# A change to a kernel

A Trainium2 kernel in Tile. Each change is traced through the code before it is run; then its result is given, and at the end why.

## The inputs

From the reference program:

~~~python
D_MODEL = 1024
BATCH = 1
SEQ = 1024
DEPTH = 1
HEAD_DIM = 64
N_ATTN_HEADS = 16
D_ATTN = N_ATTN_HEADS * HEAD_DIM
N_RWKV_HEADS = D_MODEL // HEAD_DIM
D_RWKV = N_RWKV_HEADS * HEAD_DIM
ROPE_DIM = HEAD_DIM // 4
ROPE_THETA = 500000.0
DILATED_GROUPS = ((128, 1), (512, 4), (2048, 16))
BLOCK = 128
DECAY_LORA = 64
ICLR_LORA = 64
GATE_LORA = 128
D_FF = -(-8 * D_MODEL // (3 * 256)) * 256
RMS_EPS = 1e-6
GN_EPS = 64e-5
N_BRANCHES = 2
D_SHIFTED = 3 * D_RWKV + DECAY_LORA + ICLR_LORA + GATE_LORA
D_IN_PROJ = 3 * D_ATTN + D_SHIFTED + N_BRANCHES * D_MODEL
kernel_name = "hybrid_dilated_attn_rwkv7_block"
_drawn_inputs = setup_inputs
def setup_inputs(seed: int = 0) -> dict:
    key = jax.random.key(seed)
    ks = jax.random.split(key, 22)
    f32 = jnp.float32
    L = DEPTH
    def nrm(k, shape, scale):
        return jax.random.normal(k, shape, f32) * scale
    return {
        "x": nrm(ks[0], (BATCH, SEQ, D_MODEL), 1.0),
        "norm_mix_g": 1.0 + nrm(ks[1], (L, D_MODEL), 0.02),
        "w_in": nrm(ks[2], (L, D_MODEL, D_IN_PROJ), D_MODEL ** -0.5),
        "shift_mu": jax.random.uniform(ks[3], (L, D_SHIFTED), f32),
        "decay_w0": jax.random.uniform(ks[4], (L, D_RWKV), f32, -6.0, 1.0),
        "decay_w2": nrm(ks[5], (L, DECAY_LORA, D_RWKV), 0.1 * DECAY_LORA ** -0.5),
        "iclr_a0": nrm(ks[6], (L, D_RWKV), 0.1),
        "iclr_a2": nrm(ks[7], (L, ICLR_LORA, D_RWKV), 0.1 * ICLR_LORA ** -0.5),
        "gate_g2": nrm(ks[8], (L, GATE_LORA, D_RWKV), GATE_LORA ** -0.5),
        "k_k": 0.85 + nrm(ks[9], (L, D_RWKV), 0.02),
        "k_a": 1.0 + nrm(ks[10], (L, D_RWKV), 0.02),
        "r_k": nrm(ks[11], (L, N_RWKV_HEADS, HEAD_DIM), 0.1),
        "ln_x_w": 1.0 + nrm(ks[12], (L, D_RWKV), 0.02),
        "ln_x_b": nrm(ks[13], (L, D_RWKV), 0.02),
        "proj_attn": nrm(ks[14], (L, D_ATTN, D_MODEL), D_ATTN ** -0.5),
        "proj_rwkv": nrm(ks[15], (L, D_RWKV, D_MODEL), D_RWKV ** -0.5),
        "w_out": nrm(ks[16], (L, D_MODEL, D_MODEL), D_MODEL ** -0.5),
        "norm_ffn_g": 1.0 + nrm(ks[17], (L, D_MODEL), 0.02),
        "ffn_w_gate": nrm(ks[18], (L, D_MODEL, D_FF), D_MODEL ** -0.5),
        "ffn_w_up": nrm(ks[19], (L, D_MODEL, D_FF), D_MODEL ** -0.5),
        "ffn_w_down": nrm(ks[20], (L, D_FF, D_MODEL), D_FF ** -0.5),
        "norm_final_g": 1.0 + nrm(ks[21], (D_MODEL,), 0.02),
    }
def setup_inputs(seed=0):
    import zlib
    import numpy as np
    out = dict(_drawn_inputs(seed))
    spreads = {}
    factors = {'norm_mix_g': 4.18,
     'decay_w2': 64.0,
     'iclr_a0': 4.132,
     'iclr_a2': 4.331,
     'k_k': 200.0,
     'k_a': 8.0,
     'ln_x_w': 200.0,
     'ln_x_b': 200.0,
     'norm_ffn_g': 31.512,
     'norm_final_g': 20.729}
    for name, (base, spread) in spreads.items():
        noise = np.random.default_rng([zlib.crc32(name.encode()), seed]).standard_normal(out[name].shape)
        drawn = base * np.exp(spread * noise) if base else spread * noise
        out[name] = __import__('jax').numpy.asarray(drawn.astype(out[name].dtype))
    for name, factor in factors.items():
        out[name] = (out[name] * factor).astype(out[name].dtype)
    return out
~~~

## The kernel

This version passes the check below. Parts that the changes do not touch are left out, as marked.

~~~python
from contextlib import ExitStack
import numpy as np
import concourse.bass as bass
import concourse.tile as tile
from concourse import mybir
from concourse.masks import make_identity
F32 = mybir.dt.float32
F32R = mybir.dt.float32r
BF16 = mybir.dt.bfloat16
AF = mybir.ActivationFunctionType
ALU = mybir.AluOpType
PSUM = bass.MemoryType.PSUM
P = 128
S = 1024
DM = 1024
KT = DM // P
# ... lines 17 to 19 left out
HALF = 512
NF = 2816 // P
L = 64
NCH = HALF // L
# ... lines 24 to 29 left out
S1 = 0.7
SE = 0.6
PB = (4, 4)
GATES = ((0, 1, 2), {1: (3,), 3: (4,), 5: (5,), 7: (6,), 9: (7,), 11: (8,), 13: (9,), 14: (10, 11), 15: (12, 13, 14)}, {7: (15,)})
DECAY = float(np.exp(np.float64(-0.5)))
C_K, C_V, C_SH, C_LORA, C_GLO, C_GA, C_GB = 1024, 2048, 3072, 6144, 6272, 6400, 7424
def host_constants():
    half = 8
    inv = np.float32(500000.0) ** (-np.arange(half, dtype=np.float32) * np.float32(2.0 / 16))
    ang = np.arange(S, dtype=np.float32)[:, None] * inv.astype(np.float32)[None, :]
    cos, sin = np.cos(ang).astype(np.float32).T, np.sin(ang).astype(np.float32).T
    rc = np.ones((P, S), np.float32)
    rs = np.zeros((P, S), np.float32)
# ... lines 43 to 48 left out
    d = 7 * P + np.arange(P)[:, None] - np.arange(S)[None, :]
# ... lines 50 to 70 left out
VECS = [
    ("norm_mix_g", 0, 8), ("shift_mu", 8, 26), ("decay_w0", 34, 8), ("iclr_a0", 42, 8),
    ("k_k", 50, 8), ("k_a", 58, 8), ("r_k", 66, 8), ("ln_x_w", 74, 8), ("ln_x_b", 82, 8),
    ("norm_ffn_g", 90, 8),
# ... lines 75 to 80 left out
def mixed(*jobs):
    live = [[g, (e - s) / n, s + 0.5 * (e - s) / n] for g, n, s, e in jobs]
    while live:
        j = min(live, key=lambda j: j[2])
        j[2] += j[1]
        try:
            next(j[0])
        except StopIteration:
            live.remove(j)
            continue
        yield j[0]
def run(*jobs, first_only=False):
    n = jobs[0][1]
    for g in mixed(*jobs):
        if g is jobs[0][0]:
            n -= 1
            if first_only and n == 0:
                return
class K:
    def __init__(self, ctx, tc, a):
        self.ctx, self.tc, self.nc, self.a = ctx, tc, tc.nc, a
        pool = lambda n, b, **k: ctx.enter_context(tc.tile_pool(name=n, bufs=b, **k))
        self.const = pool("const", 1)
# ... lines 104 to 110 stand in the diff
        for i in range(4):
            nc.sync.dma_start(self.xt[i], a["x"][0, i * P : (i + 1) * P, :])
        self.ident = self.const.tile([P, P], F32, name="ident")
        make_identity(nc, self.ident)
        self.eps = self.const.tile([P, 2], F32, name="eps")
        nc.vector.memset(self.eps[:, 0:1], 1e-6)
        nc.vector.memset(self.eps[:, 1:2], 64e-5)
        self.vec = self.const.tile([P, NV], F32, name="vec")
        self.omu = self.const.tile([P, 26], F32, name="omu")
        self.oka = self.const.tile([P, 8], F32, name="oka")
        nc.scalar.preload_act_table_set("sqrt_and_others")
        for names, eng in ((VECS[:1], nc.sync), (VECS[1:], nc.gpsimd)):
            rows = self.wp.tile([P, P], F32, tag="wraw", name=f"rows{len(names)}", bufs=3)
            nc.vector.memset(rows, 0.0)
            for n, o, c in names:
                src = a[n].rearrange("l (c p) -> (l c) p", p=P) if n != "r_k" else a[n].rearrange(
                    "l (c x) d -> (l c) (x d)", x=2)
                eng.dma_start(rows[o : o + c, :], src)
            pt = self.psg.tile([P, HALF], F32, tag="g", name=f"pvec{len(names)}")
            nc.tensor.transpose(pt[:, :P], rows, self.ident)
            o, e = names[0][1], names[-1][1] + names[-1][2]
            nc.vector.tensor_copy(self.vec[:, o:e], pt[:, o:e])
        self.w_lora = self.weights(a["w_in"][0][:, C_LORA : C_LORA + P], "lora")
# ... lines 134 to 136 left out
        nc.vector.tensor_scalar(out=self.omu, in0=mu, scalar1=-1.0, scalar2=1.0, op0=ALU.mult, op1=ALU.add)
        ka = self.vec[:, V0["k_a"] : V0["k_a"] + 8]
        nc.vector.tensor_scalar(out=self.oka, in0=ka, scalar1=-1.0, scalar2=1.0, op0=ALU.mult, op1=ALU.add)
    def v(self, name, i):
        o = V0[name] + i
        return self.vec[:, o : o + 1]
    def rstd(self, pool, src, name):
        nc = self.nc
        junk = pool.tile([P, DM], F32, tag="nj", name=f"nj_{name}", bufs=1)
        st = pool.tile([P, 2], F32, tag="nst", name=f"nst_{name}", bufs=4)
        nc.scalar.activation(junk, src, AF.Square, accum_out=st[:, 0:1])
        nc.scalar.activation(st[:, 0:1], st[:, 0:1], AF.Sqrt, bias=self.eps[:, 0:1], scale=1.0 / DM)
        nc.vector.reciprocal(out=st[:, 1:2], in_=st[:, 0:1])
        return st[:, 1:2]
    def act(self, name, half):
        return [self.hp.tile([P, KT, HALF], F32R, tag=f"{x}{half}", name=f"{name}{x}{half}") for x in ("hi", "lo")]
    def to_features(self, xs, dst, half, gname, psum):
        nc = self.nc
        hi, lo = dst
        for f in range(KT):
            pt = psum.tile([P, HALF], F32, tag="tr", name=f"trf_{gname}_{half}_{f}")
            for j in range(4):
                nc.tensor.transpose(pt[:, j * P : (j + 1) * P], xs[j][:, f * P : (f + 1) * P], self.ident)
            g = self.v(gname, f)
            nc.scalar.activation(hi[:, f, :], pt, AF.Copy, scale=g)
            nc.vector.scalar_tensor_tensor(out=lo[:, f, :], in0=pt, scalar=g, in1=hi[:, f, :],
                                           op0=ALU.mult, op1=ALU.subtract)
    def weights(self, src, name, lo_eng=None):
        nc = self.nc
        src = src.rearrange("(k p) m -> p k m", p=P)
        out = []
        n = KT // 2
        for i in range(2):
            raw = self.wp.tile([P, n, P], F32, tag="wraw", name=f"wr_{name}_{i}", bufs=3)
            nc.sync.dma_start(raw, src[:, i * n : (i + 1) * n, :])
            whi = self.wp.tile([P, n, P], F32R, tag="whi", name=f"wh_{name}_{i}", bufs=3)
            wlo = self.wp.tile([P, n, P], F32R, tag="wlo", name=f"wl_{name}_{i}", bufs=3)
            nc.scalar.copy(whi, raw)
            (lo_eng or nc.vector).tensor_tensor(out=wlo, in0=raw, in1=whi, op=ALU.subtract)
            out += [(whi[:, k, :], wlo[:, k, :]) for k in range(n)]
        return out
    def gemm(self, w, act, half, name, psum=None):
        g = self.gemm_steps(w, act, half, name, psum)
        while True:
            try:
                next(g)
            except StopIteration as e:
                return e.value
    def gemm_steps(self, w, act, half, name, psum=None):
        nc = self.nc
        hi, lo = act[half]
        pg = (psum or self.psg).tile([P, HALF], F32, tag="g", name=f"pg_{name}_{half}")
        n = 3 * KT
        i = 0
        for k, (whi, wlo) in enumerate(w):
            for lw, rx in ((whi, hi), (whi, lo), (wlo, hi)):
                nc.tensor.matmul(pg, lw, rx[:, k, :], start=(i == 0), stop=(i == n - 1))
                i += 1
            if k % 2 == 1 and k < KT - 1:
                yield
        return pg
    def first_norm(self):
        nc, tc = self.nc, self.tc
        self.h = []
        with tc.tile_pool(name="n0", bufs=1) as pool, tc.tile_pool(name="n0p", bufs=3, space=PSUM) as ps:
            self.setup(pool)
            for half in range(2):
                xs = []
                for j in range(4):
                    i = half * 4 + j
                    xt = self.xt[i]
                    r = self.rstd(pool, xt, f"x{i}")
                    nc.vector.tensor_scalar(out=xt, in0=xt, scalar1=r, scalar2=None, op0=ALU.mult)
                    xs.append(xt)
                self.h.append(self.act("h", half))
                self.to_features(xs, self.h[half], half, "norm_mix_g", ps)
    def attention(self, oa, fill, ob, pb):
        nc, tc, a = self.nc, self.tc, self.a
        with ExitStack() as ctx:
            pool = lambda n, b, **k: ctx.enter_context(tc.tile_pool(name=n, bufs=b, reuse_waits="tile", **k))
# ... lines 217 to 229 left out
            for pr in range(NPAIR):
# ... lines 231 to 234 left out
                else:
                    rest = chain_of([self.gate_gemm(m) for m in fill.get(pr, ())] + [self.proj_rwkv(ob, pb)])
                    run((self.attn_soft(pr, oa), SOFT, 0.0, 0.4), (rest, 80, 0.0, 1.0), first_only=True)
        return rest
    def attn_gemm(self, pr):
        nc, sb, ps, h = self.nc, self.sb, self.ps, self.h
# ... lines 241 to 243 left out
        def put():
            if late:
                u, t = late.pop()
                pt = ps.tile([P, HALF], F32, tag="pt", name=f"ptv{pr}_{u}", bufs=2)
# ... lines 248 to 250 left out
                dst = vt[:, 4 * u : 4 * u + 4]
# ... lines 252 to 255 left out
        for u in range(2):
            pg = yield from self.later(self.gemm_steps(w, h, u, f"v{pr}"), put)
# ... lines 258 to 271 left out
    def attn_qk(self, pr, kind, off):
        nc, sb, h, stk = self.nc, self.sb, self.h, self.stk
        w_in = self.a["w_in"][0]
        w = self.weights(w_in[:, off + pr * P : off + (pr + 1) * P], f"{kind}{pr}", nc.gpsimd)
        for u in range(2):
            nm = f"{kind}{pr}_{u}"
            cs = slice(u * HALF, (u + 1) * HALF)
            pg = yield from self.gemm_steps(w, h, u, nm)
# ... lines 280 to 291 left out
            for hh in range(2):
                A, B = hh * HD, (1 - hh) * HD
                st = sb.tile([P, HALF], F32R, tag=f"st{kind}{hh}", name=f"st_{nm}_{hh}",
# ... lines 295 to 307 left out
        nc, sb, ps, nbias, stk = self.nc, self.sb, self.ps, self.nbias, self.stk
        nm = f"{pr}_{g}_{hh}"
# ... lines 310 to 339 left out
        nc, sb, ps = self.nc, self.sb, self.ps
        nm = f"{pr}_{g}_{hh}"
# ... lines 342 to 352 left out
                pt = ps.tile([P, HALF], F32, tag="pt", name=f"pt{nm}_{kb}", bufs=2)
# ... lines 354 to 366 left out
        A = hh * HD
# ... lines 368 to 397 left out
        nc, a, h, sb = self.nc, self.a, self.h, self.rb
# ... lines 399 to 407 left out
        for i, A in enumerate(R):
# ... lines 409 to 414 left out
        for dst, nm, c0, i, tag in ((la, "lora", C_LORA, 24, "rk"), (gl, "glo", C_GLO, 25, "tt")):
# ... lines 416 to 443 left out
                    pg = self.rp.tile([P, HALF], F32, tag=("pm", "lv", "pm", "st")[n % 4], name=f"pl{kind}{pr}_{u}",
                                      bufs=2 - n % 2)
# ... lines 446 to 455 left out
    def rwkv(self, sd, ad, gd, ob, first, fill):
        nc, tc, a = self.nc, self.tc, self.a
        with ExitStack() as ctx:
            pool = lambda n, b, **k: ctx.enter_context(tc.tile_pool(name=n, bufs=b, reuse_waits="tile", **k))
# ... lines 460 to 502 left out
        nc, a, sb = self.nc, self.a, self.rb
        h = self.h
        for kind in kinds:
# ... lines 506 to 516 left out
        c0 = C_GA + m * P
# ... lines 518 to 525 left out
        nc, sb = self.nc, self.rb
        hi = sb.tile([P, HALF], F32R, tag="hsh", name=f"hsh_{nm}", bufs=1)
        lo = sb.tile([P, HALF], F32R, tag="hsl", name=f"hsl_{nm}", bufs=1)
        nc.scalar.copy(hi, src)
        nc.vector.tensor_tensor(out=lo, in0=src, in1=hi, op=ALU.subtract)
        pss = self.rp.tile([P, HALF], F32, tag="st", name=f"pm{nm}", bufs=1)
        nc.tensor.matmul(pss, self.bones, hi, start=True, stop=False)
        nc.tensor.matmul(pss, self.bones, lo, start=False, stop=True)
        return pss
    def rsqrt(self, x, nm):
        nc, sb = self.nc, self.rb
# ... lines 537 to 539 left out
        nc.scalar.activation(y, y, AF.Exp, scale=-0.5)
# ... lines 541 to 543 left out
    def rwkv_feat(self, n, dd):
        nc, sb, ps = self.nc, self.rb, self.rp
        V, A_, T_ = nc.vector, nc.scalar, nc.tensor
        pr, u = n // 2, n % 2
        nm = f"{pr}_{u}"
        ms, cs = slice(pr * P, (pr + 1) * P), slice(u * HALF, (u + 1) * HALF)
        f = lambda tag, bufs=1, shape=None: sb.tile(shape or [P, HALF], F32, tag=tag, name=f"{tag}_{nm}", bufs=bufs)
        pm = lambda n, shape=None: ps.tile(shape or [P, HALF], F32, tag="pm", name=f"pm{n}_{nm}", bufs=2)
# ... lines 552 to 555 left out
        TT, STT, TS = V.tensor_tensor, V.scalar_tensor_tensor, V.tensor_scalar
        sd, ad = dd
        sg, at = f("sg"), f("at", 2)
        nc.sync.dma_start(sg, sd[ms, cs])
        nc.sync.dma_start(at, ad[ms, cs])
        V.tensor_tensor_scan(sg, self.reset, sg, 0.0, op0=ALU.mult, op1=ALU.add)
        pt = f("pt", 3, [P, NCH, L + 1])
# ... lines 563 to 565 left out
        A_.activation(pi, sg, AF.Exp, scale=DECAY)
# ... lines 567 to 569 left out
        A_.activation(sq, k, AF.Square, scale=col("k_k"))
# ... lines 571 to 577 left out
        A_.activation(ka, at, AF.Identity, scale=col("k_a"), bias=self.oka[:, pr : pr + 1])
        TT(out=k, in0=k, in1=ka, op=ALU.mult)
        TT(out=at, in0=at, in1=kk, op=ALU.mult)
        self.feat[n] = (pt, pi, kk, at)
        yield
    def rwkv_pre(self, n):
        nc, sb, ps = self.nc, self.rb, self.rp
        V, A_, T_ = nc.vector, nc.scalar, nc.tensor
        pr, u = n // 2, n % 2
        nm = f"{pr}_{u}"
        ms, cs = slice(pr * P, (pr + 1) * P), slice(u * HALF, (u + 1) * HALF)
        f = lambda tag, bufs=1, shape=None: sb.tile(shape or [P, HALF], F32, tag=tag, name=f"{tag}_{nm}", bufs=bufs)
        pm = lambda n, shape=None: ps.tile(shape or [P, HALF], F32, tag="pm", name=f"pm{n}_{nm}", bufs=2)
# ... lines 591 to 594 left out
        TT, STT, TS = V.tensor_tensor, V.scalar_tensor_tensor, V.tensor_scalar
        lv = lambda n, shape: ps.tile(shape, F32, tag="lv", name=f"lv{n}_{nm}", bufs=1)
        r, k = (self.xm[x, pr, u] for x in "rk")
        pt, pi, kk, at = self.feat[n]
        ab = f("ab", 2, [P, NCH, 2, 2, L])
        bk = f("bk", 1, [P, NCH, 2, L])
        for hh, A, _ in heads:
# ... lines 602 to 623 left out
        for hh, A, _ in heads:
# ... lines 625 to 640 left out
        for par, src in ((0, H0), (1, H1)):
# ... lines 642 to 653 left out
        pb = self.head_sums(rk, f"bonus_{nm}")
        TT(out=rk, in0=pb, in1=v, op=ALU.mult)
# ... lines 656 to 667 left out
        td, tdt = f("td", 1, [P, NCH, 4, 16]), f("tdt", 1, [P, NCH, 4, 16])
        for i, (dst, eng) in enumerate(((td, nc.gpsimd), (tdt, nc.vector))):
# ... lines 670 to 673 left out
        td, tdt = (t.rearrange("p c b j -> p c (b j)") for t in (td, tdt))
# ... lines 675 to 700 left out
        TT(out=tt, in0=pw, in1=tdt, op=ALU.add)
# ... lines 702 to 718 left out
    def rwkv_chain(self, n, gd, ob):
        nc, sb, ps = self.nc, self.rb, self.rp
        V, A_, T_ = nc.vector, nc.scalar, nc.tensor
        pr, u = n // 2, n % 2
        nm = f"{pr}_{u}"
        ms, cs = slice(pr * P, (pr + 1) * P), slice(u * HALF, (u + 1) * HALF)
        f = lambda tag, bufs=1, shape=None: sb.tile(shape or [P, HALF], F32, tag=tag, name=f"{tag}_{nm}", bufs=bufs)
        pm = lambda n, shape=None: ps.tile(shape or [P, HALF], F32, tag="pm", name=f"pm{n}_{nm}", bufs=2)
# ... lines 727 to 729 left out
        TT, STT, TS = V.tensor_tensor, V.scalar_tensor_tensor, V.tensor_scalar
        ab, aab, tt, sv, uv, bkt, rk, pt = (self.unit[n][x] for x in "ab aab tt sv uv bkt rk pt".split())
        gt = f("gg")
        nc.sync.dma_start(gt, gd[ms, cs])
        py = ps.tile([P, HALF], F32, tag="py", name=f"py_{nm}", bufs=1)
        cp = lambda n: ps.tile([P, HALF], F32, tag="ch", name=f"ch{n}_{nm}", bufs=1)
        for c in range(NCH):
# ... lines 737 to 742 left out
            pu = cp(f"u{c}")
# ... lines 744 to 748 left out
            if not (u == 1 and c == NCH - 1):
                nsv, ncx = (sv, c + 1) if c < NCH - 1 else (self.svs[n + 1], 0)
                s2 = f("s2", 1, [P, L])
                for hh, A, _ in heads:
                    A_.activation(s2[A], sv[A, c, hh, :], AF.Copy, scale=pt[A, c, L : L + 1])
                pd = cp(f"d{c}")
                for hh, A, _ in heads:
                    T_.matmul(pd[A, 0:L], bkt[:, c, A], uv[:, c, hh, :], start=True, stop=True)
                for hh, A, _ in heads:
                    STT(out=nsv[A, ncx, hh, :], in0=pd[A, 0:L], scalar=pt[A, c, L : L + 1], in1=s2[A],
                        op0=ALU.mult, op1=ALU.add)
            for hh, A, _ in heads:
                y = py[A, c * L : c * L + L]
                T_.matmul(y, sv[:, c, hh, :], ab[:, c, hh, 1, :], start=True, stop=False)
                T_.matmul(y, uv[A, c, hh, :], aab[A, c, 1, :], start=False, stop=True)
            yield
        sq = f("sy")
        A_.activation(sq, py, AF.Square)
        pvr = self.head_sums(sq, f"var_{nm}")
        A_.activation(sq, pvr, AF.Identity, scale=1.0 / HD, bias=self.eps[:, 1:2])
        self.rsqrt(sq, f"var_{nm}")
        TT(out=sq, in0=py, in1=sq, op=ALU.mult)
        A_.activation(sq, sq, AF.Identity, scale=col("ln_x_w"), bias=col("ln_x_b"))
        TT(out=sq, in0=sq, in1=rk, op=ALU.add)
        TT(out=sq, in0=sq, in1=gt, op=ALU.mult)
        nc.sync.dma_start(ob[ms, cs], sq)
    def load_act(self, src, halves, bufs):
        nc = self.nc
        n = 0
        for u, (hi, lo) in enumerate(halves):
            for k in range(KT):
                pool, tag, b = bufs[n % len(bufs)]
                n += 1
                raw = pool.tile([P, HALF], F32, tag=tag, name=f"or{src.tensor.name}{u}_{k}", bufs=b)
                nc.sync.dma_start(raw, src[k * P : (k + 1) * P, u * HALF : (u + 1) * HALF])
                nc.scalar.copy(hi[:, k, :], raw)
                nc.vector.tensor_tensor(out=lo[:, k, :], in0=raw, in1=hi[:, k, :], op=ALU.subtract)
                if k % 2:
                    yield
    def proj_rwkv(self, ob, pb):
        nc = self.nc
        act = [self.act("ob", u) for u in range(2)]
        yield from self.load_act(ob, act, ((self.wp, "wraw", 3), (self.sb, "rt", 2)))
        for m in range(KT):
            ms = slice(m * P, (m + 1) * P)
            w = self.weights(self.a["proj_rwkv"][0][:, ms], f"pb{m}")
            for u in range(2):
                pg = yield from self.gemm_steps(w, act, u, f"pb{m}")
                t = self.wp.tile([P, HALF], F32, tag="sh", name=f"pbt{m}_{u}", bufs=2)
                nc.vector.tensor_copy(t, pg)
                nc.sync.dma_start(pb[ms, u * HALF : (u + 1) * HALF], t)
                yield
    def merge(self, x1, oa, pb, rest):
        nc, tc, a = self.nc, self.tc, self.a
        NQ = 4
        W = DM // NQ
        wq = []
        def w_quarter(pool, q):
            hi, lo = (pool.tile([P, KT, W], F32R, tag=x, name=f"wo{x}{q}") for x in ("woh", "wol"))
            for k in range(0, KT, 2):
                raw = self.wp.tile([P, 2, W], F32, tag="wraw", name=f"wor{q}_{k}", bufs=3)
                src = a["w_out"][0][k * P : (k + 2) * P, q * W : (q + 1) * W]
                nc.sync.dma_start(raw, src.rearrange("(k p) m -> p k m", p=P))
                nc.scalar.copy(hi[:, k : k + 2, :], raw)
                nc.gpsimd.tensor_tensor(out=lo[:, k : k + 2, :], in0=raw, in1=hi[:, k : k + 2, :], op=ALU.subtract)
            wq.append((hi, lo))
        for i in range(8):
            nc.gpsimd.dma_start(x1[:, i, :], a["x"][0, i * P : (i + 1) * P, :])
        pool = lambda n, b, **k: tc.tile_pool(name=n, bufs=b, reuse_waits="tile", **k)
        with pool("woa", 1) as wa, pool("mgq", 2, space=PSUM) as ps:
            with pool("mg", 2) as sb, pool("oa", 1) as op:
                oact = [[op.tile([P, KT, HALF], F32R, name=f"oa{x}{u}") for x in ("hi", "lo")] for u in range(2)]
                for _ in chain_of([self.load_act(oa, oact, [(sb, x, 2) for x in ("sga", "sgb")]), rest]):
                    pass
                macts = [self.act("m", u) for u in range(2)]
                w_pa = lambda m: self.weights(a["proj_attn"][0][:, m * P : (m + 1) * P], f"pa{m}")
                nxt = w_pa(0)
                for m in range(KT):
                    ms = slice(m * P, (m + 1) * P)
                    w = nxt
                    if m < KT - 1:
# ... lines 830 to 832 left out
                    for u in range(2):
                        cs = slice(u * HALF, (u + 1) * HALF)
                        sa, sg = (sb.tile([P, HALF], F32, tag=x, name=f"{x}{m}_{u}") for x in ("sga", "sgb"))
                        t = self.wp.tile([P, HALF], F32, tag="sh", name=f"pbl{m}_{u}", bufs=2)
                        nc.sync.dma_start(t, pb[ms, cs])
                        nc.sync.dma_start(sg, self.gates[DM + m * P : DM + (m + 1) * P, cs])
                        nc.sync.dma_start(sa, self.gates[ms, cs])
                        nc.scalar.activation(sg, sg, AF.Sigmoid)
                        nc.scalar.activation(sa, sa, AF.Sigmoid)
                        nc.gpsimd.tensor_tensor(out=t, in0=t, in1=sg, op=ALU.mult)
                        pg = self.gemm(w, oact, u, f"pa{m}")
                        nc.vector.tensor_tensor(out=sa, in0=pg, in1=sa, op=ALU.mult)
                        nc.vector.tensor_tensor(out=sa, in0=sa, in1=t, op=ALU.add)
                        hi, lo = macts[u]
                        nc.scalar.copy(hi[:, m, :], sa)
                        nc.vector.tensor_tensor(out=lo[:, m, :], in0=sa, in1=hi[:, m, :], op=ALU.subtract)
            with pool("wob", NQ - 1) as wb:
                for q in range(1, NQ):
                    w_quarter(wb, q)
                for q, (whi, wlo) in enumerate(wq):
                    for i in range(8):
                        mhi, mlo = macts[i // 4]
                        ts_ = slice(i % 4 * P, (i % 4 + 1) * P)
                        pt = ps.tile([P, W], F32, tag="wo", name=f"wo{q}_{i}", bufs=3)
                        n = 0
                        for k in range(KT):
                            for lw, rx in ((mhi, whi), (mhi, wlo), (mlo, whi)):
                                nc.tensor.matmul(pt, lw[:, k, ts_], rx[:, k, :], start=(n == 0), stop=(n == 3 * KT - 1))
# ... lines 861 to 872 stand in the diff
                    i = half * 4 + j
# ... lines 874 to 946 stand in the diff
    k.gates = k.dram.tile([2 * DM, S], F32, name="gates")
# ... lines 948 to 956 stand in the diff
def kernel(**inputs):
    import concourse.bacc as bacc
    from concourse.bass_utils import run_bass_kernel_spmd
    nc = bacc.Bacc("TRN2", target_bir_lowering=False, num_devices=1)
    arrays, aps = {}, {}
    for name in _INS:
        arr = np.ascontiguousarray(inputs[name])
        arrays[f"in_{name}_dram"] = arr
        aps[name] = nc.dram_tensor(f"in_{name}_dram", arr.shape, mybir.dt.from_np(arr.dtype), kind="ExternalInput").ap()
    for name, arr in host_constants().items():
        arr = np.ascontiguousarray(arr)
        arrays[f"in_{name}_dram"] = arr
        aps[name] = nc.dram_tensor(f"in_{name}_dram", arr.shape, mybir.dt.from_np(arr.dtype), kind="ExternalInput").ap()
    out = nc.dram_tensor("out_0_dram", (1, S, DM), F32, kind="ExternalOutput").ap()
    with tile.TileContext(nc) as tc, ExitStack() as ctx:
        block(ctx, tc, aps, out)
    r = run_bass_kernel_spmd(nc, [arrays], core_ids=[0])
    return r.results[0]["out_0_dram"]
~~~

## The check

Each version is built for the chip and then run in the instruction-level simulator with its race detector on. The run must end, and the outputs must be finite and agree with the reference within bounds. A version can fail by a data race, a semaphore race, a deadlock, NaN or inf, wrong values, a read of memory that it has not written, or a refusal by the build. The simulator fills memory that was never written with NaN and refuses most reads of bytes that still belong to an earlier tile. Tile gives a tile its slot at its first write; tiles of one tag take their slots in the order in which the code first writes them, while other ready work may be reordered; a deadlock over slots is found when the kernel is built. The race detector takes semaphore waits and drains, with what follows from them, as order. Queue order serves between TensorE's matmuls and transposes, except in the row-tile case below; on another engine it does not order a compute instruction's write after an earlier compute instruction's read, whatever the distance. It also counts as data races, when nothing orders them, two engines on one PSUM bank and 32-partition quadrant, reads included; two matmuls from different row tiles of one tiling mode into one bank and quadrant; and two Pool instructions in which different Q7 cores both read or both write the same 16 partitions, the cores being counted from each operand's start partition. A wait on an engine's compute instruction covers its earlier compute instructions. Most reads of SBUF or PSUM bytes last written under another tensor's name are refused, padding included.

## Change 1, to the kernel above

~~~diff
--- before.py
+++ after.py
@@ -104,7 +104,8 @@
         self.wp = pool("wp", 2)
         self.dram = pool("dram", 1, space=bass.MemoryType.DRAM)
         self.hp = pool("h", 1)
-        self.psg = pool("psg", 2, space=PSUM)
+        self.psg_ctx = ExitStack()
+        self.psg = self.psg_ctx.enter_context(tc.tile_pool(name="psg", bufs=2, space=PSUM, reuse_waits="tile"))
     def setup(self, n0):
         nc, a = self.nc, self.a
         self.xt = [n0.tile([P, DM], F32, tag="xt", name=f"xt{i}", bufs=8) for i in range(8)]
@@ -861,12 +862,13 @@
                                 n += 1
                         dst = x1[:, i, q * W : (q + 1) * W]
                         nc.vector.tensor_tensor(out=dst, in0=pt, in1=dst, op=ALU.add)
-                return self.second_norm(x1)
-    def second_norm(self, x1):
+    def second_norm(self, xp, x1, sp4, s3):
         tc, nc = self.tc, self.nc
+        H = KT // 2
         acts = []
         with tc.tile_pool(name="n2", bufs=1, reuse_waits="tile") as pool, \
                 tc.tile_pool(name="n2p", bufs=3, space=PSUM, reuse_waits="tile") as ps:
+            raws = {}
             for half in range(2):
                 xs = []
                 for j in range(4):
@@ -874,73 +876,295 @@
                     r = self.rstd(pool, x1[:, i, :], f"y{i}")
                     xt = pool.tile([P, DM], F32, tag="xt", name=f"yt{i}", bufs=5)
                     nc.vector.tensor_scalar(out=xt, in0=x1[:, i, :], scalar1=r, scalar2=None, op0=ALU.mult)
+                    nc.gpsimd.dma_start(self.x1d[i * P : (i + 1) * P, :], x1[:, i, :])
                     xs.append(xt)
-                acts.append(self.act("h2", half))
-                self.to_features(xs, acts[half], half, "norm_ffn_g", ps)
-        return acts
-    def ffn(self, h2, x1, out, FC=2):
+                hi, lo = self.act("h2", half)
+                acts.append((hi, lo))
+                for f in (0, 4, 1, 5, 2, 6, 3, 7):
+                    pt = ps.tile([P, HALF], F32, tag="tr", name=f"trf_norm_ffn_g_{half}_{f}")
+                    for j in range(4):
+                        nc.tensor.transpose(pt[:, j * P : (j + 1) * P], xs[j][:, f * P : (f + 1) * P], self.ident)
+                    g = self.v("norm_ffn_g", f)
+                    raw = pool.tile([P, HALF], F32, tag=f"a{half}", name=f"a{half}_{f}", bufs=8 if half == 0 else 4)
+                    nc.vector.tensor_scalar(out=raw, in0=pt, scalar1=g, scalar2=None, op0=ALU.mult)
+                    nc.scalar.activation(hi[:, f, :], pt, AF.Copy, scale=g)
+                    nc.vector.tensor_tensor(out=lo[:, f, :], in0=raw, in1=hi[:, f, :], op=ALU.subtract)
+                    raws[half, f] = raw
+            s12 = xp.tile([P, 2, KT, HALF], F32R, tag="x1", name="s12")
+            for k in range(H):
+                a11, a12, a21, a22 = raws[0, k], raws[0, k + H], raws[1, k], raws[1, k + H]
+                s1, s2 = (pool.tile([P, HALF], F32, tag="ss", name=f"s{x}_{k}", bufs=4) for x in "12")
+                nc.gpsimd.tensor_tensor(out=s1, in0=a21, in1=a22, op=ALU.add)
+                nc.gpsimd.tensor_tensor(out=s2, in0=s1, in1=a11, op=ALU.subtract)
+                self.split(s1, s12[:, 0, k, :], s12[:, 1, k, :])
+                self.split(s2, s12[:, 0, k + H, :], s12[:, 1, k + H, :])
+                nc.gpsimd.tensor_tensor(out=a12, in0=a12, in1=s2, op=ALU.subtract)
+                self.split(a12, sp4[:, 0, k, :], sp4[:, 1, k, :])
+                nc.gpsimd.tensor_tensor(out=s3[:, k, :], in0=a11, in1=a21, op=ALU.subtract)
+        return acts, s12
+    def split(self, src, hi, lo, eng=None):
+        nc = self.nc
+        nc.scalar.copy(hi, src)
+        (eng or nc.vector).tensor_tensor(out=lo, in0=src, in1=hi, op=ALU.subtract)
+    def ffn(self, xp, x1, out):
         nc, tc, a = self.nc, self.tc, self.a
-        with tc.tile_pool(name="ff", bufs=2, reuse_waits="tile") as sb, \
-                tc.tile_pool(name="ffq", bufs=2, space=PSUM, reuse_waits="tile") as ps:
-            gf = sb.tile([P, DM], F32, name="gf", bufs=1)
-            nc.gpsimd.dma_start(gf, a["norm_final_g"].unsqueeze(0).broadcast_to([P, DM]))
-            nch = NF // FC
-            for c in range(nch):
-                fs, wd = [], []
-                for f in range(c * FC, (c + 1) * FC):
-                    fsl = slice(f * P, (f + 1) * P)
-                    eng = nc.gpsimd if f == 0 else nc.vector
-                    wg = self.weights(a["ffn_w_gate"][0][:, fsl], f"fg{f}", eng)
-                    wu = self.weights(a["ffn_w_up"][0][:, fsl], f"fu{f}", eng)
-                    fhi = sb.tile([P, S], F32R, tag="fhi", name=f"fhi{f}", bufs=2 * FC)
-                    flo = sb.tile([P, S], F32R, tag="flo", name=f"flo{f}", bufs=2 * FC)
-                    ts = []
-                    for u in range(2):
-                        pg = self.gemm(wg, h2, u, f"fg{f}")
-                        t = sb.tile([P, HALF], F32, tag="ft", name=f"ft{f}_{u}", bufs=4)
-                        nc.scalar.activation(t, pg, AF.Silu)
-                        ts.append(t)
-                    for u, t in enumerate(ts):
-                        cs = slice(u * HALF, (u + 1) * HALF)
-                        pu = self.gemm(wu, h2, u, f"fu{f}", ps)
-                        nc.vector.tensor_tensor(out=t, in0=pu, in1=t, op=ALU.mult)
-                        nc.scalar.copy(fhi[:, cs], t)
-                        nc.vector.tensor_tensor(out=flo[:, cs], in0=t, in1=fhi[:, cs], op=ALU.subtract)
-                    fs.append((fhi, flo))
-                    raw = sb.tile([P, DM], F32, tag="wdr", name=f"wdr{f}", bufs=2)
-                    nc.sync.dma_start(raw, a["ffn_w_down"][0][fsl, :])
-                    dhi = sb.tile([P, DM], F32R, tag="wdh", name=f"wdh{f}", bufs=FC + 1)
-                    dlo = sb.tile([P, DM], F32R, tag="wdl", name=f"wdl{f}", bufs=FC + 1)
-                    nc.scalar.copy(dhi, raw)
-                    nc.gpsimd.tensor_tensor(out=dlo, in0=raw, in1=dhi, op=ALU.subtract)
-                    wd.append((dhi, dlo))
-                for i in range(8):
-                    ts_ = slice(i * P, (i + 1) * P)
-                    for n in range(2):
-                        ns = slice(n * HALF, (n + 1) * HALF)
-                        pd = ps.tile([P, HALF], F32, tag="d", name=f"pd{c}_{i}_{n}", bufs=4)
-                        q = 0
-                        for (fhi, flo), (dhi, dlo) in zip(fs, wd):
-                            for lw, rx in ((fhi, dhi), (fhi, dlo), (flo, dhi)):
-                                nc.tensor.matmul(pd, lw[:, ts_], rx[:, ns], start=(q == 0), stop=(q == 3 * FC - 1))
-                                q += 1
-                        nc.vector.tensor_tensor(out=x1[:, i, ns], in0=pd, in1=x1[:, i, ns], op=ALU.add)
-                        if c == nch - 1:
-                            if n == 0:
-                                st = sb.tile([P, 3], F32, tag="zst", name=f"zst{i}", bufs=4)
-                            junk = sb.tile([P, HALF], F32, tag="zj", name=f"zj{i}_{n}", bufs=2)
-                            nc.scalar.activation(junk, x1[:, i, ns], AF.Square, accum_out=st[:, n : n + 1])
-                            if n == 0:
-                                nc.vector.tensor_scalar(out=st[:, 0:1], in0=st[:, 0:1], scalar1=1.0 / DM, scalar2=1e-6,
-                                                        op0=ALU.mult, op1=ALU.add)
-                    if c == nch - 1:
-                        nc.scalar.activation(st[:, 1:2], st[:, 1:2], AF.Sqrt, bias=st[:, 0:1], scale=1.0 / DM)
-                        nc.vector.reciprocal(out=st[:, 2:3], in_=st[:, 1:2])
-                        for n in range(2):
-                            ns = slice(n * HALF, (n + 1) * HALF)
-                            nc.vector.scalar_tensor_tensor(out=x1[:, i, ns], in0=x1[:, i, ns], scalar=st[:, 2:3],
-                                                           in1=gf[:, ns], op0=ALU.mult, op1=ALU.mult)
-                            nc.sync.dma_start(out[0, ts_, ns], x1[:, i, ns])
+        V, T_ = nc.vector, nc.tensor
+        TT = V.tensor_tensor
+        NP = NF // 2
+        H = KT // 2
+        fd = [self.dram.tile([7, P, HALF], F32, name=f"fd{j}") for j in range(NP)]
+        td = [self.dram.tile([4, P, HALF], F32, name=f"td{j}") for j in range(NP)]
+        FI = {n: i for i, n in enumerate(("A11", "S2", "A12", "S3", "S1", "A22", "S4"))}
+        pool = lambda n, b, **k: tc.tile_pool(name=n, bufs=b, reuse_waits="tile", **k)
+        with ExitStack() as ctx:
+            hs = ctx.enter_context(pool("hs", 1))
+            sp4 = hs.tile([P, 2, H, HALF], F32R, name="sp4")
+            s3 = hs.tile([P, H, HALF], F32, name="s3")
+            acts, s12 = self.second_norm(xp, x1, sp4, s3)
+            sb = ctx.enter_context(pool("ff", 1))
+            ps = ctx.enter_context(pool("ffq", 6, space=PSUM))
+            ft = lambda tag, nm, bufs: sb.tile([P, HALF], F32, tag=tag, name=nm, bufs=bufs)
+            def finish(j, f):
+                s1, s2, s3, s4 = (ft("fs", f"fs{x}_{j}", 4) for x in "1234")
+                P_ = nc.gpsimd.tensor_tensor
+                P_(out=s1, in0=f["A21"], in1=f["A22"], op=ALU.add)
+                P_(out=s2, in0=s1, in1=f["A11"], op=ALU.subtract)
+                P_(out=s3, in0=f["A11"], in1=f["A21"], op=ALU.subtract)
+                P_(out=s4, in0=f["A12"], in1=s2, op=ALU.subtract)
+                for n, t in (("A11", f["A11"]), ("A22", f["A22"]), ("A12", f["A12"]), ("S1", s1), ("S2", s2), ("S3", s3),
+                             ("S4", s4)):
+                    nc.sync.dma_start(fd[j][FI[n]], t)
+            def down_sums(j):
+                w = sb.tile([P, 2, 2, HALF], F32, tag="wr", name=f"wd{j}", bufs=4)
+                src = a["ffn_w_down"][0][2 * j * P : (2 * j + 2) * P, :]
+                nc.sync.dma_start(w, src.rearrange("(x p) (n m) -> p x n m", p=P, n=2))
+                b11, b12, b21, b22 = w[:, 0, 0], w[:, 0, 1], w[:, 1, 0], w[:, 1, 1]
+                P_ = nc.gpsimd.tensor_tensor
+                P_(out=b11, in0=b12, in1=b11, op=ALU.subtract)
+                P_(out=b12, in0=b22, in1=b12, op=ALU.subtract)
+                P_(out=b22, in0=b22, in1=b11, op=ALU.subtract)
+                P_(out=b21, in0=b21, in1=b22, op=ALU.subtract)
+                nc.sync.dma_start(td[j].rearrange("x p m -> p x m"), w.rearrange("p x n m -> p (x n) m"))
+            def load(j):
+                r = {}
+                for kind, name in (("g", "ffn_w_gate"), ("u", "ffn_w_up")):
+                    t = r[kind] = sb.tile([P, KT, 2, P], F32, tag="wr", name=f"w{kind}{j}", bufs=4)
+                    src = a[name][0][:, 2 * j * P : (2 * j + 2) * P]
+                    nc.sync.dma_start(t.rearrange("p k x m -> p k (x m)"), src.rearrange("(k p) m -> p k m", p=P))
+                return r
+            f = {}
+            for x in range(2):
+                fsl = slice(x * P, (x + 1) * P)
+                wg = self.weights(a["ffn_w_gate"][0][:, fsl], f"fg{x}")
+                wu = self.weights(a["ffn_w_up"][0][:, fsl], f"fu{x}")
+                for u in range(2):
+                    pg = self.gemm(wg, acts, u, f"fg{x}")
+                    t = f[f"A{u + 1}{x + 1}"] = ft("gf", f"gf0_{x}_{u}", 6)
+                    nc.scalar.activation(t, pg, AF.Silu)
+                for u in range(2):
+                    t = f[f"A{u + 1}{x + 1}"]
+                    pu = self.gemm(wu, acts, u, f"fu{x}")
+                    TT(out=t, in0=pu, in1=t, op=ALU.mult)
+                if x == 0:
+                    raw = {1: load(1)}
+            hi, lo = acts[1]
+            for k in range(H):
+                self.split(s3[:, k, :], hi[:, k, :], lo[:, k, :])
+            of = lambda t, ks: (t[0][:, ks, :], t[1][:, ks, :])
+            two = lambda t, ks: (t[:, 0, ks, :], t[:, 1, ks, :])
+            k0, k1 = slice(0, H), slice(H, KT)
+            A = {"A11": of(acts[0], k0), "A12": of(acts[0], k1), "A22": of(acts[1], k1), "S3": of(acts[1], k0),
+                 "S1": two(s12, k0), "S2": two(s12, k1), "S4": two(sp4, k0)}
+            finish(0, f)
+            ORDER = (("A11", "B11", "a"), ("S2", "T2", "b"), ("A12", "B21", "a"), ("S3", "T3", "c"), ("S1", "T1", "d"),
+                     ("A22", "T4", "c"), ("S4", "B22", "d"))
+            steps = [(j, p, kind) for j in range(1, NP) for p in range(7) for kind in "gu"]
+            tsum, ops, banks, res, feats = {}, {}, {}, {}, {}
+            def prep(j, p, kind):
+                if p == 0 and kind == "g":
+                    down_sums(j - 1)
+                    if j == NP - 1:
+                        down_sums(j)
+                if p == 4 and kind == "g" and j + 1 < NP:
+                    raw[j + 1] = load(j + 1)
+                w = raw[j][kind]
+                b11, b12, b21, b22 = w[:, 0:H, 0], w[:, 0:H, 1], w[:, H:KT, 0], w[:, H:KT, 1]
+                nm = f"{kind}{j}"
+                P_ = nc.gpsimd.tensor_tensor
+                if p == 0:
+                    t1 = self.wp.tile([P, H, P], F32, tag="wraw", name=f"t1{nm}", bufs=3)
+                    t2 = sb.tile([P, H, P], F32, tag="t2", name=f"t2{nm}", bufs=2)
+                    P_(out=t1, in0=b12, in1=b11, op=ALU.subtract)
+                    P_(out=t2, in0=b22, in1=t1, op=ALU.subtract)
+                    P_(out=b12, in0=b22, in1=b12, op=ALU.subtract)
+                    tsum[nm] = t1, t2
+                t1, t2 = tsum[nm]
+                if p == 3:
+                    P_(out=t2, in0=b21, in1=t2, op=ALU.subtract)
+                src = {"B11": b11, "B21": b21, "B22": b22, "T1": t1, "T2": t2, "T3": b12, "T4": t2}[ORDER[p][1]]
+                hi = self.wp.tile([P, H, P], F32R, tag="whi", name=f"fh{nm}_{p}", bufs=3)
+                lo = self.wp.tile([P, H, P], F32R, tag="wlo", name=f"fl{nm}_{p}", bufs=3)
+                self.split(src, hi, lo)
+                ops[j, p, kind] = hi, lo
+            def products(j, p, kind):
+                an, _, bank = ORDER[p]
+                ahi, alo = A[an]
+                whi, wlo = ops.pop((j, p, kind))
+                first = p in (0, 1, 3, 4)
+                if first:
+                    banks[kind, bank] = ps.tile([P, HALF], F32, tag="m", name=f"m{kind}{bank}{j}")
+                pm = banks[kind, bank]
+                n = 0
+                for k in range(H):
+                    for lw, rx in ((whi, ahi), (whi, alo), (wlo, ahi)):
+                        T_.matmul(pm, lw[:, k, :], rx[:, k, :], start=(first and n == 0), stop=(n == 3 * H - 1),
+                                  skip_group_check=True)
+                        n += 1
+                return pm
+            def evacuate(j, p, kind, pm):
+                r = res
+                nm = f"{kind}{j}"
+                g = kind == "g"
+                new = lambda n: ft("gf", f"{n}{nm}", 6) if g else ft("uu", f"{n}{nm}", 4)
+                P_ = nc.gpsimd.tensor_tensor
+                F = feats.setdefault(j, {})
+                if p == 0:
+                    r[kind, "u2"] = new("u2")
+                    nc.scalar.copy(r[kind, "u2"], pm)
+                elif p == 1:
+                    TT(out=r[kind, "u2"], in0=pm, in1=r[kind, "u2"], op=ALU.add)
+                elif p == 2:
+                    if g:
+                        F["A11"] = new("c11")
+                        nc.scalar.activation(F["A11"], pm, AF.Silu)
+                    else:
+                        TT(out=F["A11"], in0=pm, in1=F["A11"], op=ALU.mult)
+                elif p == 3:
+                    r[kind, "u3"] = new("u3")
+                    TT(out=r[kind, "u3"], in0=pm, in1=r[kind, "u2"], op=ALU.add)
+                else:
+                    dst, add, name = {4: ("u3", "u3", "A22"), 5: ("c21", "u2", "A21"), 6: ("u2", "u2", "A12")}[p]
+                    if p == 5:
+                        r[kind, dst] = new("c21")
+                    t = r[kind, dst]
+                    TT(out=t, in0=pm, in1=r[kind, add], op=ALU.add)
+                    if g:
+                        F[name] = t
+                        nc.scalar.activation(t, t, AF.Silu)
+                    else:
+                        P_(out=F[name], in0=t, in1=F[name], op=ALU.mult)
+                        if p == 6:
+                            finish(j, F)
+            LEAD = 2
+            for s in range(-LEAD, len(steps)):
+                if s + LEAD < len(steps):
+                    prep(*steps[s + LEAD])
+                if s >= 0:
+                    evacuate(*steps[s], products(*steps[s]))
+        self.psg_ctx.close()
+        with ExitStack() as ctx:
+            up = ctx.enter_context(pool("fu", 1))
+            sb = ctx.enter_context(pool("fw", 1))
+            ps = ctx.enter_context(pool("fo", 8, space=PSUM))
+            u2, u3 = (up.tile([P, 4, HALF], F32, name=n) for n in ("du2", "du3"))
+            x1 = xp.tile([P, 8, DM], F32, tag="x1", name="x1b")
+            gf = sb.tile([P, DM], F32, name="gnf", bufs=1)
+            wdn = a["ffn_w_down"][0]
+            PRODS = (("A11", "B11", 0), ("S2", "T2", 1), ("A12", "B21", 0), ("S3", "T3", 1), ("S1", "T1", 0),
+                     ("A22", "T4", 1), ("S4", "B22", 0))
+            TI = {"T1": 0, "T3": 1, "T4": 2, "T2": 3}
+            keep = []
+            def operand(p, j):
+                fn, wn, _ = PRODS[p]
+                fr, wr = (sb.tile([P, HALF], F32, tag="raw", name=f"{x}{p}_{j}", bufs=8) for x in ("fr", "wr"))
+                nc.sync.dma_start(fr, fd[j][FI[fn]])
+                if wn in TI:
+                    src = td[j][TI[wn]]
+                else:
+                    r0, c0 = 2 * j + (wn[1] == "2"), int(wn[2] == "2")
+                    src = wdn[r0 * P : (r0 + 1) * P, c0 * HALF : (c0 + 1) * HALF]
+                nc.sync.dma_start(wr, src)
+                if p == 6 and j < KT:
+                    (fh, fl), (wh, wl) = ((h[:, j, :], l[:, j, :]) for h, l in keep)
+                else:
+                    fh, fl, wh, wl = (sb.tile([P, HALF], F32R, tag=x, name=f"d{x}{p}_{j}", bufs=4)
+                                      for x in ("fh", "fl", "wh", "wl"))
+                self.split(fr, fh, fl)
+                self.split(wr, wh, wl)
+                return fh, fl, wh, wl
+            def mm(pt, o, i, n, first, last):
+                fh, fl, wh, wl = o
+                ts_ = slice(i * P, (i + 1) * P)
+                for x, (lw, rx) in enumerate(((fh, wh), (fh, wl), (fl, wh))):
+                    T_.matmul(pt, lw[:, ts_], rx, start=(first and n == 0 and x == 0),
+                              stop=(last and x == 2), skip_group_check=True)
+            lo_, up_ = slice(0, HALF), slice(HALF, DM)
+            st = {}
+            def square(i, n):
+                if i not in st:
+                    st[i] = sb.tile([P, 4], F32, tag="zst", name=f"zst{i}", bufs=8)
+                junk = sb.tile([P, HALF], F32, tag="zj", name=f"zj{i}_{n}", bufs=2)
+                nc.scalar.activation(junk, x1[:, i, n * HALF : (n + 1) * HALF], AF.Square, accum_out=st[i][:, n : n + 1])
+            def store(i):
+                s = st[i]
+                V.tensor_scalar(out=s[:, 0:1], in0=s[:, 0:1], scalar1=1.0 / DM, scalar2=1e-6, op0=ALU.mult, op1=ALU.add)
+                nc.scalar.activation(s[:, 2:3], s[:, 1:2], AF.Sqrt, bias=s[:, 0:1], scale=1.0 / DM)
+                V.reciprocal(out=s[:, 3:4], in_=s[:, 2:3])
+                for n in range(2):
+                    ns = slice(n * HALF, (n + 1) * HALF)
+                    V.scalar_tensor_tensor(out=x1[:, i, ns], in0=x1[:, i, ns], scalar=s[:, 3:4], in1=gf[:, ns],
+                                           op0=ALU.mult, op1=ALU.mult)
+                    nc.sync.dma_start(out[0, i * P : (i + 1) * P, ns], x1[:, i, ns])
+            def done(p, i, pt):
+                P_ = nc.gpsimd.tensor_tensor
+                if p == 0:
+                    nc.scalar.copy(u2[:, i, :], pt)
+                elif p == 1:
+                    TT(out=u2[:, i, :], in0=pt, in1=u2[:, i, :], op=ALU.add)
+                    for r, c in ((4 + i, lo_), (i, up_)):
+                        P_(out=x1[:, r, c], in0=x1[:, r, c], in1=u2[:, i, :], op=ALU.add)
+                elif p == 2:
+                    TT(out=x1[:, i, lo_], in0=pt, in1=x1[:, i, lo_], op=ALU.add)
+                    square(i, 0)
+                elif p == 3:
+                    TT(out=u3[:, i, :], in0=pt, in1=u2[:, i, :], op=ALU.add)
+                    P_(out=x1[:, 4 + i, up_], in0=x1[:, 4 + i, up_], in1=u3[:, i, :], op=ALU.add)
+                else:
+                    r, c, n = {4: (4 + i, up_, 1), 5: (4 + i, lo_, 0), 6: (i, up_, 1)}[p]
+                    TT(out=x1[:, r, c], in0=pt, in1=x1[:, r, c], op=ALU.add)
+                    square(r, n)
+                    if p > 4:
+                        store(r)
+            banks = {}
+            seq = [(p, j) for p in range(7) for j in range(NP)]
+            LEAD = 2
+            o = {}
+            for s in range(-LEAD, len(seq)):
+                if s + LEAD < len(seq):
+                    p, j = seq[s + LEAD]
+                    if (p, j) == (6, 0):
+                        keep = [self.act("dk", x) for x in range(2)]
+                    o[p, j] = operand(p, j)
+                if s < 0:
+                    continue
+                p, j = seq[s]
+                if (p, j) == (0, 4):
+                    nc.gpsimd.dma_start(x1, self.x1d.rearrange("(i p) m -> p i m", p=P))
+                    nc.gpsimd.dma_start(gf, a["norm_final_g"].unsqueeze(0).broadcast_to([P, DM]))
+                b, first = PRODS[p][2], p in (0, 1, 3, 4)
+                if first and j == 0:
+                    banks[b] = [ps.tile([P, HALF], F32, tag="o", name=f"o{p}_{i}") for i in range(4)]
+                if p < 6:
+                    for i in range(4):
+                        mm(banks[b][i], o[p, j], i, j, first, j == NP - 1)
+                    if j == NP - 1:
+                        for i in range(4):
+                            done(p, i, banks[b][i])
+                elif j == NP - 1:
+                    for i in range(4):
+                        for x in range(NP):
+                            mm(banks[b][i], o[6, x], i, x, False, x == NP - 1)
+                        done(6, i, banks[b][i])
 def block(ctx, tc, a, out):
     k = K(ctx, tc, a)
     d = {n: k.dram.tile([DM, S], F32, name=n) for n in ("oa", "ob", "pb", "sd", "ad", "gd")}
@@ -948,9 +1172,11 @@
     k.first_norm()
     k.rwkv(d["sd"], d["ad"], d["gd"], d["ob"], *GATES[:2])
     rest = k.attention(d["oa"], GATES[2], d["ob"], d["pb"])
-    x1 = ctx.enter_context(tc.tile_pool(name="x1", bufs=1, reuse_waits="tile")).tile([P, 8, DM], F32, name="x1")
-    h2 = k.merge(x1, d["oa"], d["pb"], rest)
-    k.ffn(h2, x1, out)
+    k.x1d = k.dram.tile([S, DM], F32, name="x1d")
+    xp = ctx.enter_context(tc.tile_pool(name="x1", bufs=1, reuse_waits="tile"))
+    x1 = xp.tile([P, 8, DM], F32, tag="x1", name="x1")
+    k.merge(x1, d["oa"], d["pb"], rest)
+    k.ffn(xp, x1, out)
 _INS = ["x", "norm_mix_g", "w_in", "shift_mu", "decay_w0", "decay_w2", "iclr_a0", "iclr_a2", "gate_g2", "k_k", "k_a",
         "r_k", "ln_x_w", "ln_x_b", "proj_attn", "proj_rwkv", "w_out", "norm_ffn_g", "ffn_w_gate", "ffn_w_up",
         "ffn_w_down", "norm_final_g"]
~~~

### Trace

1. Hunks in order.
 - `psg`: opened through `psg_ctx`, with `reuse_waits="tile"`.
 - `merge`: no longer returns `second_norm`.
 - `second_norm`: stores x1 to DRAM `x1d`, keeps raw tiles `a0`/`a1`, builds `s12`, `sp4` and `s3`.
 - `split`: new helper.
 - `ffn` phase 1: gate/up as one Winograd level, pools `hs`, `ff`, `ffq`, DRAM `fd`/`td`.
 - `ffn` phase 2: down product, pools `fu`, `fw`, `fo`, with `x1b`.
 - `block`: `x1d`, and pool `xp` with tag "x1".

2. PSUM banks. `second_norm`: psg 2 + n2p 3 = 5, since `mgq` closed with merge's `with`. Phase 1: 2 + `ffq` 6 = 8. Phase 2: `self.psg_ctx.close()` precedes `fo` with 8, giving 8. `ffq` left with its ExitStack, so psg is the last PSUM pool open when it closes.

3. SBUF, phase 1, bytes per partition. `hp` has four 16384 tiles, 65536. `xp` 32768. `hs`: 16384 + 8192 = 24576. `ff`: fs 8192, wr 4 x 8192 = 32768, gf 12288, uu 8192, t2 4096, total 65536. Printed `wp` tags: wraw, whi, wlo at 6144 each and sh 4096 by its printed tiles, total 22528. Sum 210944, about 1,900 below about 212,800. Does const fit? Its left-out lines hide the exact sum, but merge holds the same const and wp: hp 65536, x1 32768, wp 22528, woa 16384 (woh and wol, 8192 each), mg 8192, oa 65536, total 210944. The two totals are equal, and the merge layout builds already. `n2` is about 57472 against ff's 65536. Phase 2's fu + fw come to 73984 without hs, a total of 194816. Space holds.

4. Does `a1` deadlock? Eight tiles take four slots, and the reader loop comes later in the code. Write order is f = 0, 4, 1, 5, 2, 6, 3, 7. Tile a1_2 needs one of those four released, for instance a1_0. Its readers are the lo subtract, `s1` for k=0 and `s3[:, 0]`. `s1` needs a21 = a1_0 and a22 = a1_4, both among the first four. k=0 frees two slots for 2 and 6, and k=1 frees 1 and 5 for 3 and 7. A blocked write lets ready work go ahead.

5. Does that loop wait on anything blocked? `s12` shares the single "x1" slot, so x1 must be released. Its last readers are rstd, the `tensor_scalar` into yt, and the DMA to `x1d`, for all eight i. yt5 to yt7 need xt slots from half 0, whose transposes fill `a0` with 8 slots, so no reader of x1 depends on the k loop. The `ss` tag has 4 slots with 2 per k. No cycle.

6. Algebra of operands. S1 = A21+A22, S2 = S1-A11, S3 = A11-A21, S4 = A12-S2. `raws[half, k]` and `raws[half, k + H]` match row = token half, column = k half. Weights: t1 = b12-b11, t2 = b22-t1, then `b12` becomes b22-b12 = T3. At p=3 t2 becomes b21-T2, the negative of the usual T4, so it is added later. Is T2 split before the overwrite? The split is at p=1 and Tile orders the write after that read. T4 is taken at p=5 and T1 at p=4. t1 stays in wraw, 2 of 3 slots.

7. Outputs, j=1. Bank a holds P1, copied to u2; p=1 makes U2 = P1+P6; p=2 adds P2 into bank a, C11. p=3 gives U3 = U2+P7. p=4: P5+U3 = C22. p=5: bank c holds P7 plus A22·T4, plus U2 = C21. p=6: bank d holds P5+P3, plus U2 = C12. All four are the Winograd results. j=5 and j=10 repeat this; `finish(j, F)` runs at p=6, kind u.

8. Accumulation resumed after `stop=True`. The Trainium skill's PSUM page says last_mm has no effect and the bits stay set until the next first_mm in that bank and quadrant. Each tile is a whole [P, 512] bank, so the p=2 matmul with start False adds onto P1. The ScalarE copy between leaves the bits alone and is a tracked reader.

9. gd takes one released by then: gb's is free after p=1, ga's after p=2. The next j's ga takes one of those left, released by p=2. Weight splits: 3 slots for steps s, s+1, s+2. `wr`: wg1, wu1, wd0, wg2; wu2 needs a release, from wd0 after its DMA or wg1 after p=6, and neither waits on j=2. `gf`: 4 initial tiles + u2, c11; u3g1 waits on `finish(0, f)`, already written in the code. `uu` uses 3 of 4.

10. Overwrites in acts: s3 is split into `acts[1]` k0 after the first two feature blocks' gemms read it. A21 is not a Winograd operand, so nothing needs it later.

11. `down_sums`: b11 = T1, b12 = T3, b22 = b22-T1 = T2, b21 = b21-T2. Through "(x n)" the indices are 0, 1, 3, 2, matching `TI`. j 0 to 9 are called at p=0 of j+1, and 10 at j=10: all eleven written. `finish` writes all seven `FI` entries. Every phase 2 read has a writer.

12. Phase 2. At p=1 U2 goes to x1[4+i, lo] and x1[i, up]; p=2 completes C11; p=3 adds U3 to x1[4+i, up]; p=4 adds P5; p=5 adds P7+T4 product; p=6 adds P5+P3. Squares: top rows p=2 (n=0), p=6 (n=1); bottom rows p=4 (n=1), p=5 (n=0). `store` follows both in each case, so all zst columns it reads are written. Eight zst tiles take eight slots.

13. `o` banks: p=0 four, p=1 four, p=3 waits on `done(2)`, p=4 on the p=1 or p=3 family; p=3's are held to p=5 while p=1's and p=0's are already free. At p=6, j 0 to 7 sit in the `keep` tiles (KT = 8 columns), and j 8, 9, 10 use 3 of 4 fh/fl/wh/wl slots. `dk` reuses hi0..lo1, whose last readers are phase 1 products.

14. `x1b` at step (0, 4): the DMA needs s12 released by phase 1 matmuls and the x1d stores landed. It writes all 8 rows, before the first x1 read at `done(1)`. The load of `gf` is likewise before `store`. Names: sb, ps and banks are rebound only after phase 1 closures finish.

15. Engine rules: each new Pool tensor_tensor has SBUF operands only and starts at partition 0, which keeps cores aligned. DVE takes one PSUM input each time. DMAs keep F32 on both sides. All matmul operands of `ffn` are F32R written by `split`, `weights` or the norm. The matmuls use full 128 rows, so no row tiles meet.

16. Accuracy: one Winograd level with hi/lo splits adds modest cancellation, and the dropped term is lo·lo. The exact bound is not printed.

17. No fault found. The riskiest new access is the `a1` reuse ahead of its code-later readers, closed by `for f in (0, 4, 1, 5, 2, 6, 3, 7)`. Residual doubts are the tight space (equal to merge's total) and rounding. The forecast is a pass.

Verdict before the run: it passes the check (chance of passing: 82 in 100).

### Result

The version passed the check. It also gave the right result on a Trainium2 chip.

## Why change 1 passed

A near version deadlocked:

~~~text
DeadlockException: Deadlock detected!
Tile x1b_22595 (needed by I-22733, InstDMACopy from kernel.py::1151) is waiting for a slot of tag 'x1' of pool 'x1' (bufs=1); all of that tag's slots are held by s12_19263.
Tile wd1_19861 (needed by I-19862, InstDMACopy from kernel.py::940) is waiting for a slot of tag 'wr' of pool 'ff' (bufs=4); all of that tag's slots are held by wg1_19450, wg2_19743, wu1_19452, wu2_19745.
Tile t2u1_19624 (needed by I-19626, InstTensorTensor from kernel.py::997) is waiting for a slot of tag 'wraw' of pool 'wp' (bufs=3); all of that tag's slots are held by t1g1_19614, t1u1_19623, t2g1_19615.
[cut]
~~~

From that version to this one:

~~~diff
--- before.py
+++ after.py
@@ -993,5 +993,6 @@
                 P_ = nc.gpsimd.tensor_tensor
                 if p == 0:
-                    t1, t2 = (self.wp.tile([P, H, P], F32, tag="wraw", name=f"t{x}{nm}", bufs=3) for x in "12")
+                    t1 = self.wp.tile([P, H, P], F32, tag="wraw", name=f"t1{nm}", bufs=3)
+                    t2 = sb.tile([P, H, P], F32, tag="t2", name=f"t2{nm}", bufs=2)
                     P_(out=t1, in0=b12, in1=b11, op=ALU.subtract)
                     P_(out=t2, in0=b22, in1=t1, op=ALU.subtract)
~~~

The narrowest place is the life of the weight sums. At `p == 0`, `prep` makes `t1` and `t2` for "g" and again for "u". `t1` is read by the T1 split at p=4. `t2` is split at p=1, rewritten at p=3 and split again at p=5. So four tiles are live together before any can be released.

In the near version all four had tag "wraw" with `bufs=3`. Its message names `t2u1` waiting while `t1g1`, `t1u1` and `t2g1` hold every slot. The release of `t1g1` lies behind the p=4 split. That split writes a "whi" tile later in its tag's order than the p=1 "u" split, which needs `t2u1`. This closes the cycle; the cut message does not print that link, so it is likely. The waits of `wd1` and `x1b` are likely its consequences.

Here `t2 = sb.tile([P, H, P], F32, tag="t2", name=f"t2{nm}", bufs=2)` leaves two long-lived tiles in "wraw" and puts two in "t2". The next j's `t1` for "g" takes the third "wraw" slot. Its `t1` for "u" and both `t2` wait on reads at p=4 and p=5 of the previous j, which come earlier in the code. The deciding rule, that same-tag tiles are first written in code order, is the stated behaviour of the builder. The counts are in the code.

The trace in hindsight. The forecast was right. Step 6 came closest, with t1 "in wraw, 2 of 3 slots", and step 9 counted "whi", "wr", "gf" and "m". Neither counted the two `t2` tiles against `bufs=2`, nor carried the tag into the next j, so the riskiest place was closed only in part; the closing step chose `a1` instead. Step 13 is false where it says "p=3 waits on `done(2)`": `done(1)` has already released the four p=1 banks, so p=3 has four free ones. Its "p=4 on the p=1 or p=3 family" is false too: p=3 has taken the p=1 slots and holds them to p=5, so p=4 takes the p=0 banks, which `done(2)` releases. Over the printed lines, the SBUF sums of step 3 recount correctly to 210944 and 194816. The build settles the space left open by the const lines, and the check and the chip run settle the rounding doubt of step 16.

To carry over. When temporaries in a shared tag stay live across several pipelined steps, count all that are alive at once, for every kind and for the next trip, against that tag's `bufs`. Then check that each awaited release needs nothing that itself depends on the waiting tile, by data or by its place in a tag's order.
